# Layer-1 retention value projection regrouped into 512-column, half-contraction weight tiles, with its loads, PSUM banks, evictions and semaphores

A Trainium2 kernel in raw Bass, reviewed for correctness before it was run.

## The reference

~~~python
import math
import jax, jax.numpy as jnp
from jax import lax
import numpy as np
D_MODEL = 1024
BATCH = 1
SEQ = 256
DEPTH = 2
N_MIXERS = 2
N_DIFF = (DEPTH + 1) // 2
N_RET = DEPTH // 2
DA_HEADS = 8
DA_HEAD_DIM = 64
DA_V_DIM = 2 * DA_HEAD_DIM
Q_BLOCK = 128
RET_HEADS = 4
RET_DK = 256
RET_DV = 512
RET_CHUNK = 128
N_EXPERTS = 64
TOP_K = 8
N_GROUPS = 8
TOPK_GROUPS = 4
EXPERT_FF = 256
SHARED_FF = 256
ROUTED_SCALE = 2.5
DISPATCH_BLOCK = 128
EPS = 1e-6
kernel_name = "hybrid_diffattn_retnet_moe_adaln"
def rmsnorm(x, g):
    xf = x.astype(jnp.float32)
    y = xf * lax.rsqrt(jnp.mean(xf * xf, axis=-1, keepdims=True) + EPS)
    return (y * g.astype(jnp.float32)).astype(x.dtype)
def alibi_slopes(n_heads):
    return 2.0 ** (-8.0 * jnp.arange(1, n_heads + 1, dtype=jnp.float32) / n_heads)
def diff_attention(xn, w_in, w_out, lq1, lk1, lq2, lk2, subln_g, layer_idx):
    B, S, _ = xn.shape
    H, dh, dv = DA_HEADS, DA_HEAD_DIM, DA_V_DIM
    proj = xn @ w_in
    q, k, v = jnp.split(proj, [2 * H * dh, 4 * H * dh], axis=-1)
    q = q.reshape(B, S, 2 * H, dh).transpose(0, 2, 1, 3) * (dh ** -0.5)
    k = k.reshape(B, S, 2 * H, dh).transpose(0, 2, 1, 3)
    v = v.reshape(B, S, H, dv).transpose(0, 2, 1, 3)
    lam_init = 0.8 - 0.6 * math.exp(-0.3 * layer_idx)
    lam = (jnp.exp(jnp.sum(lq1.astype(jnp.float32) * lk1.astype(jnp.float32)))
           - jnp.exp(jnp.sum(lq2.astype(jnp.float32) * lk2.astype(jnp.float32))) + lam_init)
    slopes2 = jnp.repeat(alibi_slopes(H), 2)
    n_blk = S // Q_BLOCK
    q_blocks = q.reshape(B, 2 * H, n_blk, Q_BLOCK, dh).transpose(2, 0, 1, 3, 4)
    kpos = jnp.arange(S)
    def one_block(args):
        qb, b_idx = args
        qpos = b_idx * Q_BLOCK + jnp.arange(Q_BLOCK)
        dist = (qpos[:, None] - kpos[None, :]).astype(jnp.float32)
        s = jnp.einsum('bhqd,bhkd->bhqk', qb, k).astype(jnp.float32) - slopes2[:, None, None] * dist
        s = jnp.where(dist >= 0, s, -jnp.inf)
        p = jax.nn.softmax(s, axis=-1).reshape(B, H, 2, Q_BLOCK, S)
        a = p[:, :, 0] - lam * p[:, :, 1]
        return jnp.einsum('bhqk,bhkv->bhqv', a.astype(v.dtype), v)
    o = lax.map(one_block, (q_blocks, jnp.arange(n_blk)))
    o = o.transpose(1, 0, 3, 2, 4).reshape(B, S, H, dv)
    o = rmsnorm(o, subln_g) * (1.0 - lam_init)
    return o.reshape(B, S, H * dv) @ w_out
def retention(xn, w_in, w_out, gn_g):
    B, S, _ = xn.shape
    H, dk, dv, C = RET_HEADS, RET_DK, RET_DV, RET_CHUNK
    n_c = S // C
    proj = (xn @ w_in).astype(jnp.float32)
    q, k, v, g = jnp.split(proj, [H * dk, 2 * H * dk, 2 * H * dk + H * dv], axis=-1)
    q = q.reshape(B, n_c, C, H, dk).transpose(1, 0, 3, 2, 4)
    k = k.reshape(B, n_c, C, H, dk).transpose(1, 0, 3, 2, 4) * (dk ** -0.5)
    v = v.reshape(B, n_c, C, H, dv).transpose(1, 0, 3, 2, 4)
    log_g = jnp.log1p(-(2.0 ** (-5.0 - jnp.arange(H, dtype=jnp.float32))))
    idx = jnp.arange(C, dtype=jnp.float32)
    diff = idx[:, None] - idx[None, :]
    decay = jnp.where(diff >= 0, jnp.exp(log_g[:, None, None] * jnp.maximum(diff, 0.0)), 0.0)
    zeta = jnp.exp(log_g[:, None] * (C - 1 - idx))
    xi = jnp.exp(log_g[:, None] * (idx + 1))
    g_c = jnp.exp(log_g * C)
    def step(R, inp):
        qc, kc, vc = inp
        inner = jnp.einsum('bhid,bhjd->bhij', qc, kc) * decay
        o = (jnp.einsum('bhij,bhjv->bhiv', inner, vc)
             + jnp.einsum('bhid,bhdv->bhiv', qc, R) * xi[:, :, None])
        R = g_c[:, None, None] * R + jnp.einsum('bhjd,bhjv->bhdv', kc * zeta[:, :, None], vc)
        return R, o
    R0 = jnp.zeros((B, H, dk, dv), jnp.float32)
    _, o = lax.scan(step, R0, (q, k, v))
    o = o.transpose(1, 0, 3, 2, 4).reshape(B, S, H, dv)
    o = rmsnorm(o, gn_g.reshape(H, dv))
    y = jax.nn.silu(g) * o.reshape(B, S, H * dv)
    return y.astype(xn.dtype) @ w_out
def moe(xm, router_w, router_b, w1, w3, w2, s_w1, s_w3, s_w2):
    B, S, D = xm.shape
    T = B * S
    E, K, BLK = N_EXPERTS, TOP_K, DISPATCH_BLOCK
    xt = xm.reshape(T, D)
    scores = jax.nn.sigmoid((xt @ router_w).astype(jnp.float32))
    choice = scores + router_b.astype(jnp.float32)
    grp = choice.reshape(T, N_GROUPS, E // N_GROUPS)
    grp_score = lax.top_k(grp, 2)[0].sum(-1)
    _, grp_idx = lax.top_k(grp_score, TOPK_GROUPS)
    grp_mask = jax.nn.one_hot(grp_idx, N_GROUPS, dtype=jnp.float32).sum(1) > 0
    choice = jnp.where(jnp.repeat(grp_mask, E // N_GROUPS, axis=1), choice, -jnp.inf)
    _, top_idx = lax.top_k(choice, K)
    top_w = jnp.take_along_axis(scores, top_idx, axis=1)
    top_w = top_w / jnp.sum(top_w, axis=-1, keepdims=True) * ROUTED_SCALE
    A = T * K
    flat_e = top_idx.reshape(A).astype(jnp.int32)
    flat_tok = jnp.arange(A, dtype=jnp.int32) // K
    flat_w = top_w.reshape(A)
    order = jnp.argsort(flat_e)
    e_s, tok_s, w_s = flat_e[order], flat_tok[order], flat_w[order]
    counts = jnp.bincount(flat_e, length=E).astype(jnp.int32)
    starts = jnp.cumsum(counts) - counts
    pad_counts = (counts + BLK - 1) // BLK * BLK
    pad_ends = jnp.cumsum(pad_counts)
    pad_starts = pad_ends - pad_counts
    dest = pad_starts[e_s] + jnp.arange(A, dtype=jnp.int32) - starts[e_s]
    n_blocks = -(-A // BLK) + E
    P = n_blocks * BLK
    buf_tok = jnp.full((P,), T, jnp.int32).at[dest].set(tok_s)
    buf_w = jnp.zeros((P,), jnp.float32).at[dest].set(w_s)
    blk_e = jnp.minimum(jnp.searchsorted(pad_ends, jnp.arange(n_blocks, dtype=jnp.int32) * BLK,
                                         side='right'), E - 1)
    x_pad = jnp.concatenate([xt, jnp.zeros((1, D), xt.dtype)], axis=0)
    def blk_step(acc, inp):
        tok, wgt, e = inp
        xb = x_pad[tok]
        h = jax.nn.silu(xb @ w1[e]) * (xb @ w3[e])
        yb = (h @ w2[e]) * wgt[:, None].astype(xb.dtype)
        return acc.at[tok].add(yb), None
    acc0 = jnp.zeros((T + 1, D), xt.dtype)
    acc, _ = lax.scan(blk_step, acc0,
                      (buf_tok.reshape(n_blocks, BLK), buf_w.reshape(n_blocks, BLK), blk_e))
    shared = (jax.nn.silu(xt @ s_w1) * (xt @ s_w3)) @ s_w2
    return (acc[:T] + shared).reshape(B, S, D)
def setup_inputs(seed: int = 0) -> dict:
    key = jax.random.key(seed)
    ks = jax.random.split(key, 25)
    D, F, SF, E = D_MODEL, EXPERT_FF, SHARED_FF, N_EXPERTS
    nrm = lambda k, shape, s: jax.random.normal(k, shape, jnp.float32) * s
    gain = lambda k, shape: 1.0 + 0.02 * jax.random.normal(k, shape, jnp.float32)
    ret_in = 2 * RET_HEADS * RET_DK + 2 * RET_HEADS * RET_DV
    return {
        "x": nrm(ks[0], (BATCH, SEQ, D), 1.0),
        "c": nrm(ks[1], (BATCH, D), 1.0),
        "norm_mix": gain(ks[2], (DEPTH, D)),
        "norm_ffn": gain(ks[3], (DEPTH, D)),
        "ada_w": nrm(ks[4], (DEPTH, D, 6 * D), 0.5 * D ** -0.5),
        "ada_b": nrm(ks[5], (DEPTH, 6 * D), 0.02),
        "da_w_in": nrm(ks[6], (N_DIFF, D, 6 * DA_HEADS * DA_HEAD_DIM), D ** -0.5),
        "da_w_out": nrm(ks[7], (N_DIFF, DA_HEADS * DA_V_DIM, D), (DA_HEADS * DA_V_DIM) ** -0.5),
        "da_lq1": nrm(ks[8], (N_DIFF, DA_HEAD_DIM), 0.1),
        "da_lk1": nrm(ks[9], (N_DIFF, DA_HEAD_DIM), 0.1),
        "da_lq2": nrm(ks[10], (N_DIFF, DA_HEAD_DIM), 0.1),
        "da_lk2": nrm(ks[11], (N_DIFF, DA_HEAD_DIM), 0.1),
        "da_subln": gain(ks[12], (N_DIFF, DA_V_DIM)),
        "ret_w_in": nrm(ks[13], (N_RET, D, ret_in), D ** -0.5),
        "ret_w_out": nrm(ks[14], (N_RET, RET_HEADS * RET_DV, D), (RET_HEADS * RET_DV) ** -0.5),
        "ret_gn": gain(ks[15], (N_RET, RET_HEADS * RET_DV)),
        "router_w": nrm(ks[16], (DEPTH, D, E), D ** -0.5),
        "router_b": nrm(ks[17], (DEPTH, E), 0.01),
        "exp_w1": nrm(ks[18], (DEPTH, E, D, F), D ** -0.5),
        "exp_w3": nrm(ks[19], (DEPTH, E, D, F), D ** -0.5),
        "exp_w2": nrm(ks[20], (DEPTH, E, F, D), F ** -0.5),
        "sh_w1": nrm(ks[21], (DEPTH, D, SF), D ** -0.5),
        "sh_w3": nrm(ks[22], (DEPTH, D, SF), D ** -0.5),
        "sh_w2": nrm(ks[23], (DEPTH, SF, D), SF ** -0.5),
        "final_norm": gain(ks[24], (D,)),
    }
def reference(x, c, norm_mix, norm_ffn, ada_w, ada_b, da_w_in, da_w_out, da_lq1, da_lk1,
              da_lq2, da_lk2, da_subln, ret_w_in, ret_w_out, ret_gn, router_w, router_b,
              exp_w1, exp_w3, exp_w2, sh_w1, sh_w3, sh_w2, final_norm):
    for i in range(DEPTH):
        mod = jax.nn.silu(c) @ ada_w[i] + ada_b[i]
        sh_a, sc_a, g_a, sh_f, sc_f, g_f = jnp.split(mod[:, None, :], 6, axis=-1)
        h = rmsnorm(x, norm_mix[i]) * (1.0 + sc_a) + sh_a
        j = i // N_MIXERS
        if i % N_MIXERS == 0:
            y = diff_attention(h, da_w_in[j], da_w_out[j], da_lq1[j], da_lk1[j],
                               da_lq2[j], da_lk2[j], da_subln[j], i)
        else:
            y = retention(h, ret_w_in[j], ret_w_out[j], ret_gn[j])
        x = x + g_a * y
        h = rmsnorm(x, norm_ffn[i]) * (1.0 + sc_f) + sh_f
        x = x + g_f * moe(h, router_w[i], router_b[i], exp_w1[i], exp_w3[i], exp_w2[i],
                          sh_w1[i], sh_w3[i], sh_w2[i])
    return rmsnorm(x, final_norm)
_drawn_inputs = setup_inputs
def setup_inputs(seed=0):
    import zlib
    import numpy as np
    out = dict(_drawn_inputs(seed))
    spreads = {}
    factors = {'da_lk1': 4.382, 'da_lq2': 4.776, 'ret_gn': 6.727, 'final_norm': 2.847}
    for name, (base, spread) in spreads.items():
        noise = np.random.default_rng([zlib.crc32(name.encode()), seed]).standard_normal(out[name].shape)
        drawn = base * np.exp(spread * noise) if base else spread * noise
        out[name] = __import__('jax').numpy.asarray(drawn.astype(out[name].dtype))
    for name, factor in factors.items():
        out[name] = (out[name] * factor).astype(out[name].dtype)
    return out
~~~

## The kernel before

This version passed the check below.

Parts that the change does not touch are left out, as marked.

~~~python
import math
from contextlib import ExitStack
import concourse.bass as bass
from concourse import mybir
F32 = mybir.dt.float32
BF16 = mybir.dt.bfloat16
F32R = mybir.dt.float32r
I32 = mybir.dt.int32
ALU = mybir.AluOpType
ACT = mybir.ActivationFunctionType
AX_X = mybir.AxisListType.X
P = 128
EPS = 1e-6
RING = 12
TW = 2048
SLOTS = 64
DA_HEADS, DA_DH = 8, 64
RET_HEADS, RET_DK = 4, 256
GROUPS, TOPG, TOPK = 8, 4, 8
ROUTED_SCALE = 2.5
FAR = 1e30
FIRST = 65536.0
LATER = [(0, 2), (0, 3), (0, 4), (1, 0), (1, 1), (1, 3), (1, 4), (0, 5), (1, 2), (1, 5)]
BESIDE = {3: 0, 6: 1, 9: 2, 10: 3}
# ... lines 25 to 42 left out
def trunk(nc, x, c, norm_mix, norm_ffn, ada_w, ada_b, da_w_in, da_w_out, da_lq1, da_lk1, da_lq2, da_lk2,
          da_subln, ret_w_in, ret_w_out, ret_gn, router_w, router_b, exp_w1, exp_w3, exp_w2,
          sh_w1, sh_w3, sh_w2, final_norm, out):
    _, T, D = x.shape
    TC, KD = T // P, D // P
    E = router_w.shape[2]
    PAIRS = E // 2
    STEPS = PAIRS // 2
    BIG_RANKS = ((0, 2, 0), (2, 5, 8), (5, 6, 4), (6, 10, 14), (10, 11, 6), (11, STEPS, 22))
    NH = D // 512
    LAM_INIT = 0.8 - 0.6 * math.exp(-0.3 * 0)
    DEPTH = 2
    DA_ITEMS = 2 * DA_HEADS
# ... lines 56 to 59 left out
    with ExitStack() as ctx:
        def sb(name, shape, dt=F32):
            return ctx.enter_context(nc.sbuf_tensor(name, shape, dt))
        def sb2(name, width):
            with nc.sbuf_tensor(name + "_r", [P, width], F32R) as as_f32r:
                pass
            return sb(name, [P, width]), as_f32r
        def sem(name):
            return ctx.enter_context(nc.semaphore(name))
        ring, ring_r = zip(*(sb2(f"ring{i}", 2 * TW) for i in range(RING // 2)))
        X = sb("X", [P, TC, D])
# ... lines 71 to 108 left out
        banks = [ctx.enter_context(nc.psum_tensor(f"bank{i}", [P, 512], F32)) for i in range(8)]
        mod_dram = nc.dram_tensor("mod_dram", [DEPTH, 6, D], F32, kind="Internal").ap()
# ... lines 111 to 143 left out
        first_high = (mods_r[:, 3 * D:5 * D], HH_r[:, 0:2 * D], arena_r[:, 10240:12288])
        def high_of(key):
            kind, l, i = key
            return first_high[i] if (kind, l) == ("mix_in", 1) and i < 3 else high[kind, l][i % 2]
        rw_hi = arena_r[:, 8192:9216].rearrange("p (k m) -> p k m", k=KD)
        rw_lo = arena_r[:, 9216:10240].rearrange("p (k m) -> p k m", k=KD)
# ... lines 150 to 154 left out
        S = arena_r[:, 5120:5376]
# ... lines 156 to 197 left out
        rk = arena[:, 5672:5676]
        third = [HH[:, 0:TW], HH[:, TW:2 * TW], mods[:, 0:TW], mods[:, TW:2 * TW], arena[:, 10240:10240 + TW], arena[:, 6784:6784 + TW]]
        third_w13 = [HH[:, :], mods[:, 0:2 * TW]]
        landed = [sem(f"landed{i}") for i in range(RING)]
        third_in = [sem(f"third_in{t}") for t in range(6)]
        tiles_used = sem("tiles_used")
        c_in, consts_in, late_consts_in, x_in = sem("c_in"), sem("consts_in"), sem("late_consts_in"), sem("x_in")
        rows0_in, rowsA_in, rowsB_in = sem("rows0_in"), sem("rowsA_in"), sem("rowsB_in")
        row2_1_in, row5_1_in = sem("row2_1_in"), sem("row5_1_in")
        pool_consts, pool_step = sem("pool_consts"), sem("pool_step")
        rows_zero = sem("rows_zero")
        c_silu, cb_ready = sem("c_silu"), sem("cb_ready")
        ada_done, bank_rows_read, rows_ready, row0_ready = (
            sem(n) for n in ("ada_done", "bank_rows_read", "rows_ready", "row0_ready"))
        mod_T_in = [sem(f"mod_T_in{n}") for n in range(4)]
        w_hi, w_lo, rw_rounded, rw_split, oT_full, oT_hi, oT_split = (
            sem(n) for n in ("w_hi", "w_lo", "rw_rounded", "rw_split", "oT_full", "oT_hi", "oT_split"))
        rows0_turned, rows_stored = sem("rows0_turned"), sem("rows_stored")
        gates_in, gate1_in, last_gain = sem("gates_in"), sem("gate1_in"), sem("last_gain")
        eps_set, sumsq, root, h_ready, h_turned, hT_act, hT_dve, hT_rounded, hT_split = (
            sem(n) for n in ("eps_set", "sumsq", "root", "h_ready", "h_turned", "hT_act", "hT_dve", "hT_rounded", "hT_split"))
        proj_done, proj_out = sem("proj_done"), sem("proj_out")
        scored, s_ready, exp_done, a_ready, a_turned, aT_ready, pv_done, o_ready = (
            sem(n) for n in ("scored", "s_ready", "exp_done", "a_ready", "a_turned", "aT_ready", "pv_done", "o_ready"))
        o_meansq, o_root, o_normed, o_turned, oT_unused = (
            sem(n) for n in ("o_meansq", "o_root", "o_normed", "o_turned", "oT_ready"))
        o_sumsq = sem("o_sumsq")
        lam_sums, lam_exp = sem("lam_sums"), sem("lam_exp")
        decay_arg, decay_exp, decay_ready = sem("decay_arg"), sem("decay_exp"), sem("decay_ready")
        out_done, first_rows_out, x_new = sem("out_done"), sem("first_rows_out"), sem("x_new")
        part_hi, rest_ready, part_mid, parts_ready = (sem(n) for n in ("part_hi", "rest_ready", "part_mid", "parts_ready"))
        scoresT_ready, weights_ready = sem("scoresT_ready"), sem("weights_ready")
        logits_done, scores_ready, chosen_ready, ranks_done, route_ready = (
            sem(n) for n in ("logits_done", "scores_ready", "chosen_ready", "ranks_done", "route_ready"))
        at_rank_ready, experts_placed, limits_ready = (sem(n) for n in ("at_rank_ready", "experts_placed", "limits_ready"))
        sh_gate, sh_up, sh_silu, sh_ready, sh_down = (sem(n) for n in ("sh_gate", "sh_up", "sh_silu", "sh_ready", "sh_down"))
        U = [{n: sem(f"{n}{l}") for n in (
            "cols_ready", "onehot_ready", "wsel_ready", "gathered", "xg_lo", "xg_hi", "w_turned", "S_turned", "w_ready", "up_done", "silu_done",
            "eh_ready", "eh_turned", "ehT_ready", "combined", "S_ready", "down0", "down1", "y_hi", "bank0_read",
            "bank1_read")}
            for l in range(DEPTH)]
        routed_done = sem("routed_done")
        dve_step = sem("dve_step")
        written = sem("written")
        def tile_src(key):
            kind, l, i = key
            if kind == "ada":
                s, q = i // 4, i % 4
                return ada_w[l].rearrange("(p k) n -> p k n", k=KD)[:, 2 * q:2 * q + 2, s * D:(s + 1) * D]
            if kind == "mix_in":
                w, at = (da_w_in[0], MIX0[i]) if l == 0 else (ret_w_in[0], i)
                return w.rearrange("(p k) n -> p k n", k=KD)[:, :, at * 256:(at + 1) * 256]
            if kind == "mix_out":
                w = (da_w_out if l == 0 else ret_w_out)[0]
                return w[i * 256:(i + 1) * 256, :].rearrange("(b p) n -> p b n", p=P)
            w = (sh_w1, sh_w3, sh_w2)[i][l]
            return w.rearrange("(p k) n -> p k n", k=KD) if i < 2 else w.rearrange("(p b) n -> p b n", b=2)
        def slot(n):
            return ring[n % RING // 2][:, (n % 2) * TW:(n % 2 + 1) * TW]
        def slot_r(n):
            return ring_r[n % RING // 2][:, (n % 2) * TW:(n % 2 + 1) * TW]
        def tile_in(n):
            return slot(n).rearrange("p (k n) -> p k n", k=KD)
        def tile_out(n):
            return slot(n).rearrange("p (b n) -> p b n", b=2)
        def arrived(eng, n):
            eng.wait_ge(landed[n % RING], 16 * loads[n])
        turns = [("proj", i) for i in range(3)]
        for i in range(3, 12):
            turns.append(("proj", i))
            if i in BESIDE:
                turns.append(("ada", BESIDE[i]))
        turns += [("ada", k) for k in range(4, 7)]
        proj0_bank = {i: banks[7 * (n % 2)] for n, (kind, i) in enumerate(turns) if kind == "proj"}
        proj1_bank = {i: banks[3 + ((i + 3) % 4 if i < 16 else (i + 1) % 2)] for i in range(24)}
        ada_bank = {k: banks[7 * (n % 2)] for n, (kind, k) in enumerate(turns) if kind == "ada"}
        ada_bank.update({7: banks[4], 8: banks[4], 9: banks[4]})
        split = [("mix_in", 0, i) for i in range(12)] + [("mix_out", 0, i) for i in range(4)] + [("shared", 0, i) for i in range(2)]
        split += [("mix_in", 1, i) for i in range(24)] + [("mix_out", 1, i) for i in range(8)] + [("shared", 1, i) for i in range(2)]
        def parts_of(key):
            hi, lo = high_of(key), slot_r(where[key])
            if key[0] == "mix_out":
                return [a.rearrange("p (b n) -> p b n", b=2) for a in (hi, lo)]
            return [a.rearrange("p (k n) -> p k n", k=KD) for a in (hi, lo)]
        oT_bank = [banks[i] for i in (1, 2, 3, 0)]
        def early(t):
            return t.rearrange("p (c h) -> p c h", c=TC)[:, :, 0:DA_HEADS - 2]
        def last_heads(t):
            return t.rearrange("p (c h) -> p c h", c=TC)[:, :, DA_HEADS - 2:DA_HEADS]
        yT_bank = [banks[(1, 2, 7)[n % 3]] for n in range(2 * RET_HEADS)]
        block = ctx.enter_context(nc.Block())
        @block.sync
        def _(sp):
            def load(n, src):
                out_rows = order[n][0] in ("mix_out", "ada") or order[n][0:3:2] == ("shared", 2)
                sp.dma_start(tile_out(n) if out_rows else tile_in(n), src).then_inc(landed[n % RING], 16)
            def load_expert(l, buf, t, pair):
                w = (exp_w1, exp_w3, exp_w1, exp_w3, exp_w2, exp_w2)[t][l][bass.ds(pair[(0, 0, 1, 1, 0, 1)[t]], 1), :, :]
                place, done = (slot(MOE0[l] + 6 * buf + t), landed[(MOE0[l] + 6 * buf + t) % RING]) if buf < 2 else (third[t], third_in[t])
                if t < 4:
                    sp.dma_start(place.rearrange("p (k n) -> p k n", k=KD), w.rearrange("o (p k) n -> p (o k) n", k=KD)
                                 ).then_inc(done, 16)
                else:
                    sp.dma_start(place.rearrange("p (b n) -> p b n", b=2), w.rearrange("o (p b) n -> p (o b) n", b=2)
                                 ).then_inc(done, 16)
            def chosen_pair(first):
                return [sp.value_load(expert_at[0:1, bass.ds(first + j, 1)], min_val=0, max_val=E - 1) for j in range(2)]
            units = [sp.alloc_register(f"sp_units{l}") for l in range(DEPTH)]
            def passes_of(l, q):
                sp.reg_add(units[l], units[l], sp.value_load(npass[0:1, bass.ds(q, 1)], min_val=1, max_val=8))
            def pair_used(l, t, q):
                if t == 0:
                    passes_of(l, q)
                if t in (0, 4):
                    sp.wait_ge(U[l]["up_done" if t == 0 else "down1"], sp.snap(units[l], min_val=1, max_val=255))
            def behind_the_mixer(l):
                def first_buffers(ts):
                    for t in ts:
                        n = MOE0[l] + t
                        if order[n - RING][0] != "pad":
                            sp.wait_ge(tiles_used, sum(order[i][0] != "expert" for i in range(n - RING + 1)))
                        load_expert(l, t // 6, t % 6, (2 * (t // 6), 2 * (t // 6) + 1))
                first_buffers((0, 1, 2, 3, 4, 5, 6, 7, 11))
                sp.wait_ge(x_new, 4 * l + 2)
                load_expert(l, 2, 3, (4, 5))
                sp.wait_ge(sh_up, l + 1)
                for t in (2, 1, 4):
                    load_expert(l, 2, t, (4, 5))
                first_buffers((8, 9))
                sp.wait_ge(parts_ready, l + 1)
                load_expert(l, 2, 0, (4, 5))
                first_buffers((10,))
                sp.wait_ge(sh_down, l + 1)
                sp.wait_ge(weights_ready, l + 1)
                load_expert(l, 2, 5, (4, 5))
                sp.wait_ge(route_ready, l + 1)
            at = 0
            for l in range(DEPTH):
                for n in range(at, MOE0[l]):
                    m = n - RING
                    if m >= 0 and order[m][0] == "expert":
                        pair_used(l - 1, (n - at) % 6, PAIRS - 2 + (n - at) // 6)
                    if order[n][0] == "pad":
                        continue
                    if m >= 0 and order[m][0] != "expert":
                        sp.wait_ge(tiles_used, sum(order[i][0] != "expert" for i in range(m + 1)))
                    load(n, tile_src(order[n]))
                behind_the_mixer(l)
                sp.reg_mov(units[l], 0)
                with sp.Fori(0, PAIRS // 3 - 1) as it:
                    for buf in range(3):
                        for t in range(6):
# ... lines 350 to 531 left out
        def _(act):
# ... lines 533 to 535 left out
            nc.scalar.activation(cs[:, :], cT[:, :], ACT.Silu).then_inc(c_silu, 1)
            def release(k):
                act.sem_inc(tiles_used, k)
            norms = [0]
# ... lines 540 to 557 left out
            def evict_hT():
# ... lines 559 to 568 left out
                def round_high(m):
                    if m in by_act:
                        act.wait_ge(hT_act, (2 * n + 1 if n else 0) + by_act.index(m) + 1)
                    else:
                        act.wait_ge(hT_dve, (2 * n - 1 if n else 0) + by_dve.index(m) + 1)
                    nc.scalar.copy(hT_hi[:, 2 * m:2 * m + 2, :], hT_full[:, 2 * m:2 * m + 2, :]).then_inc(hT_rounded, 1)
                act.wait_ge(mod_T_in[n], 1 if n == 0 else 16)
                evict(0)
# ... lines 577 to 582 left out
                round_high(3)
            def round_w(*key):
                if key in split:
                    arrived(act, where[key])
                    nc.scalar.copy(high_of(key), slot(where[key])).then_inc(w_hi, 1)
            norm_stats()
            for hd in range(RET_HEADS):
# ... lines 590 to 595 left out
            proj = [0]
            def evict_proj(dst, func=None):
                act.wait_ge(proj_done, proj[0] + 1)
                bank = proj0_bank[proj[0]] if proj[0] < 12 else proj1_bank[proj[0] - 12]
                src = bank[:, :].rearrange("p (m t) -> p m t", m=2)
                if func is None:
                    nc.scalar.copy(dst, src).then_inc(proj_out, 1)
                else:
                    nc.scalar.activation(dst, src, func).then_inc(proj_out, 1)
                proj[0] += 1
                release(1)
# ... lines 607 to 610 left out
            def round_rw(l):
                act.wait_ge(late_consts_in, 16 * 5)
                act.wait_ge(rows_stored, 192)
                nc.scalar.copy(rw_hi, rw[:, :, :]).then_inc(rw_rounded, 1)
            def moe(l):
                norm_stats()
# ... lines 617 to 619 left out
                def part_high(tc):
                    nc.scalar.copy(parts[:, tc, 0, :], h[:, tc, :]).then_inc(part_hi, 1)
                part_high(0)
                nc.scalar.activation(lexp[:, 1:2], ident[:, 0:1], ACT.Sigmoid)
# ... lines 624 to 631 left out
                for tc in range(TC):
                    act.wait_ge(rest_ready, TC * l + tc + 1)
                    nc.scalar.copy(parts[:, tc, 1, :], h[:, tc, :]).then_inc(part_mid, 1)
                act.wait_ge(sh_down, l + 1)
                release(MOE0[l] - where["shared", l, 2])
# ... lines 637 to 640 left out
                with act.Fori(0, STEPS) as it:
                    for kind in range(2):
                        n = act.value_load(npass[0:1, bass.ds(it * 2 + kind, 1)], min_val=1, max_val=(4, 8)[kind])
                        F = (256, P)[kind]
                        with act.Fori(0, n):
# ... lines 646 to 657 left out
                            for b in range(2 - kind):
                                act.wait_ge(u["eh_turned"], g * 2 + 1 + kind + b)
                                nc.scalar.copy(ehT[:, b, :], banks[2 - b][:, 0:P]).then_inc(u["ehT_ready"], 1 + kind)
                            for hf in range(NH):
                                act.wait_ge(u[f"down{hf}"], g + 1)
                                nc.scalar.copy(y[:, 0, 512 * hf:512 * hf + 512], banks[hf][:, :]).then_inc(u["y_hi"], 1)
                            act.reg_add(unit, unit, 1)
            def evict_aT(n):
                act.wait_ge(a_turned, n + 1)
                W = P * (1 + n % 2)
# ... lines 668 to 687 left out
            def exps(n):
                W = P * (1 + n % 2)
# ... lines 690 to 730 left out
            def round_oT(m):
                act.wait_ge(oT_full, m + 1)
                nc.scalar.copy(da_oT[:, 512 * m:512 * m + 512], oT_full_at[0][:, 512 * m:512 * m + 512]).then_inc(oT_hi, 1)
            evict_aT(13)
            exps(15)
# ... lines 736 to 759 left out
            mixer_out(0, 1)
            round_rw(0)
            round_w("shared", 0, 0)
            mixer_out(0, 2)
            mixer_out(0, 3)
            moe(0)
            round_w("mix_in", 1, 0)
            norm_stats()
            evict_hT()
            round_w("mix_in", 1, 1)
            act.wait_ge(ada_done, 2 + 8 + 1)
            nc.scalar.copy(raw2_1, ada_bank[8][:, 0:256]).then_inc(bank_rows_read, 1)
            def evict_proj1(i):
                if i < 4:
                    evict_proj(qT[:, 2 * i:2 * i + 2, :])
                    if i == 0:
                        release(4)
                elif i < 8:
                    if i == 4:
                        act.wait_ge(rows_stored, 320)
                    evict_proj(kT[:, 2 * (i - 4):2 * (i - 4) + 2, :])
                elif i < 16:
                    evict_proj(ret_v[:, :, 256 * (i - 8):256 * (i - 7)])
                else:
                    evict_proj(ret_sg[:, 2 * (i - 16):2 * (i - 16) + 2, :], ACT.Silu)
                round_w("mix_in", 1, i + 2)
            def keep_head(hd):
                for qb in range(TC):
                    n = 2 * hd + qb
                    act.wait_ge(pv_done, DA_ITEMS + n + 1)
                    if n >= 1:
                        act.wait_ge(o_sumsq, DA_ITEMS + n)
                    nc.scalar.activation(ret_junk, banks[5 + qb][:, :], ACT.Square, accum_out=ss[:, n:n + 1]).then_inc(o_sumsq, 1)
                    nc.scalar.copy(ret_o[:, qb, hd, :], banks[5 + qb][:, :]).then_inc(o_ready, 1)
            def round_yT(hd):
                act.wait_ge(oT_full, 4 + 4 * (hd + 1))
                nc.scalar.copy(ret_yT[:, :, hd, :], oT_full_at[1][:, 1024 * hd:1024 * hd + 1024].rearrange("p (c d) -> p c d", c=2)
                               ).then_inc(oT_hi, 1)
            for i in range(16):
                evict_proj1(i)
            keep_head(0)
            evict_proj1(16)
            keep_head(1)
            keep_head(2)
# ... lines 804 to 835 left out
        def _(pe):
            def ada(l, s, bank, ks=range(KD)):
                tiles = [where["ada", l, 4 * s + q] for q in range(4)]
                for k in ks:
                    if k % 2 == 0:
                        arrived(pe, tiles[k // 2])
                    for q in range(4):
                        ins = nc.tensor.matmul(bank[32 * q:32 * q + 32, :],
                                               cb[:, k, :], tile_out(tiles[k // 2])[:, k % 2, 256 * q:256 * q + 256],
                                               start=(k == 0), stop=(k == KD - 1))
                if k == KD - 1:
                    ins.then_inc(ada_done, 1)
            norms = [0]
            def turn_h():
                for tc in range(TC):
                    pe.wait_ge(h_ready, TC * norms[0] + tc + 1)
                    for m in range(4):
                        for kk in range(2):
                            ins = nc.tensor.transpose(
                                banks[m][:, T * kk + P * tc:T * kk + P * tc + P],
                                h[:, tc, P * (2 * m + kk):P * (2 * m + kk + 1)], ident[:, :])
                        if tc == TC - 1:
                            ins.then_inc(h_turned, 1)
                norms[0] += 1
            def hT_there(k):
                if k % 2 == 0:
                    pe.wait_ge(hT_split, 4 * (norms[0] - 1) + k // 2 + 1)
            def product(out, a, b, first, last):
                for i, (x1, x2) in enumerate(((0, 0), (0, 1), (1, 0))):
                    ins = nc.tensor.matmul(out, a[x1], b[x2], start=(first and i == 0), stop=(last and i == 2),
                                           skip_group_check=True)
                return ins
            def w_there(*key):
                pe.wait_ge(w_lo, split.index(key) + 1)
            hTs = (hT_hi, hT_lo)
            proj = [0]
            def project_half(l, i, m, bank, token_major):
                ws = parts_of(("mix_in", l, i))
                for k in range(KD):
                    if i == 0 and m == 0:
                        hT_there(k)
                    if token_major:
                        a, b = [x[:, k, P * m:P * m + P] for x in hTs], [w[:, k, :] for w in ws]
                    else:
                        a, b = [w[:, k, P * m:P * m + P] for w in ws], [x[:, k, :] for x in hTs]
                    ins = product(bank[:, 256 * m:256 * m + 256], a, b, k == 0, k == KD - 1)
                return ins
            def project(l, i, token_major):
                w_there("mix_in", l, i)
                if proj[0] >= 16:
                    pe.wait_ge(proj_out, proj[0] - 3)
                bank = proj1_bank[i]
                project_half(l, i, 0, bank, token_major)
                project_half(l, i, 1, bank, token_major).then_inc(proj_done, 1)
                proj[0] += 1
            def mix_out(l, i, tiles, src):
                w_there("mix_out", l, i)
                ws = parts_of(("mix_out", l, i))
                pe.wait_ge(oT_split, (i + 1 if l == 0 else 4 + i // 2 + 1))
                if i < tiles - 1:
                    blocks = [(b, tc, hf) for b in range(2) for tc in range(TC) for hf in range(NH)]
                else:
                    blocks = [(b, tc, hf) for tc in range(TC) for hf in range(NH) for b in range(2)]
                for b, tc, hf in blocks:
                    ins = product(banks[4 + NH * tc + hf][:, :], src(2 * i + b, tc),
                                  [w[:, b, 512 * hf:512 * hf + 512] for w in ws], i == 0 and b == 0,
                                  i == tiles - 1 and b == 1)
                    if i == tiles - 1 and b == 1 and (tc, hf) != (TC - 1, NH - 1):
                        ins.then_inc(first_rows_out, 1)
                ins.then_inc(out_done, 1)
            def da_oT_of(ch, tc):
                return [x[:, T * ch + P * tc:T * ch + P * tc + P] for x in (da_oT, oT_lo[0])]
            def ret_yT_of(ch, tc):
                at = T * (ch % 2) + P * tc
                return [ret_yT[:, ch // 2 % 2, ch // 4, at:at + P], oT_lo[1][:, T * ch + P * tc:T * ch + P * tc + P]]
            def moe(l):
                k = (7, 9)[l]
# ... lines 913 to 916 left out
                for k in range(KD):
                    hT_there(k)
                    ins = product(banks[0][:, 0:T], (rw_hi[:, k, :], rw_lo[:, k, :]), [x[:, k, :] for x in hTs],
                                  k == 0, k == KD - 1)
                ins.then_inc(logits_done, 1)
                for i in range(2):
                    if i == 0:
# ... lines 924 to 927 left out
                        ins.then_inc(scores_ready, 1)
                    w_there("shared", l, i)
                    ws = [w.rearrange("p k (m b) -> p k b m", b=2) for w in parts_of(("shared", l, i))]
                    if i == 1:
                        pe.wait_ge(chosen_ready, l + 1)
                        nc.tensor.matmul(banks[3][:, 0:E], upper[:, :], mb[:, 0, :], start=True, stop=True)
                        nc.tensor.matmul(banks[3][:, E:2 * E], ones[:, :], mb[:, 0, :], start=True, stop=False)
                        nc.tensor.matmul(banks[3][:, E:2 * E], upper[:, :], mb[:, 1, :], start=False, stop=True)
                        for tc in range(TC):
                            nc.tensor.matmul(banks[3][0:E, 2 * E:3 * E], ones[:, 0:E], mb[:, tc, :],
# ... lines 938 to 942 left out
                    for b in range(2):
                        if i == 1 and b == 1:
                            pe.wait_ge(at_rank_ready, l + 1)
                            nc.tensor.matmul(banks[3][0:1, 4 * E:5 * E], expert_id[:, 0:1], at_rank, start=True, stop=True)
                            nc.tensor.matmul(banks[3][0:1, 5 * E:6 * E], count_own[:, 0:1], at_rank, start=True, stop=True
                                             ).then_inc(experts_placed, 1)
                        for k in range(KD):
                            ins = product(banks[i][:, 256 * b:256 * b + 256], [w[:, k, b, :] for w in ws],
                                          [x[:, k, :] for x in hTs], k == 0, k == KD - 1)
                    ins.then_inc((sh_gate, sh_up)[i], 1)
                pe.wait_ge(sh_ready, l + 1)
                arrived(pe, where["shared", l, 2])
                w = tile_out(where["shared", l, 2])
                for tc in range(TC):
                    for hf in range(NH):
                        for b in range(2):
                            ins = nc.tensor.matmul(banks[4 + NH * tc + hf][:, :], shT[:, b, P * tc:P * tc + P],
                                                   w[:, b, 512 * hf:512 * hf + 512], start=(b == 0), stop=False,
                                                   skip_group_check=True)
                ins.then_inc(sh_down, 1)
                u = U[l]
                def combine(tc, hf, last=False):
                    for r in range(2):
                        ins = nc.tensor.matmul(banks[4 + NH * tc + hf][:, :], S[:, P * tc:P * tc + P],
                                               y[:, r, 512 * hf:512 * hf + 512], start=False, stop=(last and r == 1),
                                               skip_group_check=True)
                    return ins
# ... lines 970 to 973 left out
                def step_of(it, nth):
                    for kind in range(2):
# ... lines 976 to 985 left out
                        W = P // len(lanes)
                        def arrived_now(t):
                            if p % 3 < 2:
                                pe.wait_ge(landed[(t0 + t) % RING], it * 32 + 16 * loads[t0 + t])
                            else:
                                pe.wait_ge(third_in[t], it * 32 + 16 * (10 * l + p // 3 + 1))
# ... lines 992 to 1091 left out
            def bank_read(n):
                if n >= 0:
                    kind, i = turns[n]
                    pe.wait_ge(proj_out if kind == "proj" else bank_rows_read, i + 1)
            def later(k):
                bank_read(turns.index(("ada", k)) - 2)
# ... lines 1098 to 1102 left out
            def second_half(i):
                project_half(0, i, 1, proj0_bank[i], i % 3 == 2).then_inc(proj_done, 1)
                proj[0] += 1
            def scores(n):
                hd, qb = n // 2, n % 2
                pe.wait_ge(proj_out, 3 * (n // 4) + 2)
                if n >= 2:
                    pe.wait_ge(s_ready, n - 1)
# ... lines 1111 to 1122 left out
            def attend(n):
                hd, qb = n // 2, n % 2
                pe.wait_ge(aT_ready, n + 1)
                pe.wait_ge(proj_out, 3 * (n // 4) + 3)
                for kb in range(1 + qb):
                    ins = nc.tensor.matmul(banks[5 + n % 2][:, T:T + P], da_aT[:, n % 2, kb, :], da_v[:, kb, P * hd:P * hd + P],
# ... lines 1129 to 1178 left out
            pe.wait_ge(o_normed, 1)
            turn_o(0)
            turn_a(15)
            turn_o(1)
            turn_o(2)
            attend(15)
            pe.wait_ge(o_ready, DA_ITEMS)
            pe.wait_ge(bank_rows_read, 7)
            for i in range(4):
                mix_out(0, i, 4, da_oT_of)
                if i == 0:
                    pe.wait_ge(o_normed, 2)
                    turn_o(3)
            moe(0)
            pe.wait_ge(x_new, 3)
            ada(*LATER[8], ada_bank[8][:, 0:256], range(KD // 2))
            turn_h()
            ada(*LATER[8], ada_bank[8][:, 0:256], range(KD // 2, KD))
            for i in range(16):
                if i == 2:
                    pe.wait_ge(bank_rows_read, 9)
                project(1, i, token_major=(i >= 8))
            def gate_half(j, m):
                i = 16 + j
                if m == 0:
                    w_there("mix_in", 1, i)
                    pe.wait_ge(proj_out, 12 + i - 1)
                project_half(1, i, m, proj1_bank[i], False)
            def gate_tile(j):
                gate_half(j, 0)
                gate_end(j)
            def gate_end(j):
                project_half(1, 16 + j, 1, proj1_bank[16 + j], False).then_inc(proj_done, 1)
                proj[0] += 1
            def ret_scores(hd):
                if hd >= 1:
                    pe.wait_ge(s_ready, DA_ITEMS + hd)
                for kk in range(2):
                    nc.tensor.matmul(banks[0][:, 0:T], kT[:, 2 * hd + kk, 0:P], qT[:, 2 * hd + kk, :], start=(kk == 0), stop=(kk == 1))
                for kk in range(2):
                    ins = nc.tensor.matmul(banks[0][:, T:T + P], kT[:, 2 * hd + kk, P:T], qT[:, 2 * hd + kk, P:T],
                                           start=(kk == 0), stop=(kk == 1))
                ins.then_inc(scored, 1)
            def ret_attend(hd):
                pe.wait_ge(s_ready, DA_ITEMS + hd + 1)
                v = [ret_v[:, jb, 512 * hd:512 * hd + 512] for jb in range(2)]
                if hd == 0:
                    pe.wait_ge(proj_out, 28)
                else:
                    pe.wait_ge(o_ready, DA_ITEMS + 2 * hd)
                nc.tensor.matmul(banks[5][:, :], ret_s[:, 0:P], v[0], start=True, stop=True).then_inc(pv_done, 1)
                nc.tensor.matmul(banks[6][:, :], ret_s[:, P:T], v[0], start=True, stop=False)
                nc.tensor.matmul(banks[6][:, :], ret_s[:, T:T + P], v[1], start=False, stop=True).then_inc(pv_done, 1)
            def ret_turn(hd):
                for half in range(2):
                    n = 2 * hd + half
                    if n >= 3:
                        pe.wait_ge(oT_full, 4 + 2 * (n - 3) + 2)
                    for j in range(2):
                        d = P * (2 * half + j)
                        for tc in range(TC):
                            ins = nc.tensor.transpose(yT_bank[n][:, T * j + P * tc:T * j + P * tc + P],
                                                      ret_o[:, tc, hd, d:d + P], ident[:, :])
                    ins.then_inc(o_turned, 1)
            pe.wait_ge(proj_out, 12 + 8)
            ret_scores(0)
            gate_half(0, 0)
# ... lines 1246 to 1267 left out
            gate_tile(7)
            pe.wait_ge(proj_out, 35)
            pe.wait_ge(oT_full, 4 + 12)
            for i in range(2):
# ... lines 1272 to 1277 left out
        def _(dve):
# ... lines 1279 to 1286 left out
            norms = [0]
            def norm_root(last=False):
                n = norms[0]
                for tc in range(TC):
# ... lines 1291 to 1299 left out
                norms[0] += 1
            def low_part(*key):
                dve.wait_ge(w_hi, split.index(key) + 1)
                nc.vector.tensor_tensor(slot_r(where[key]), slot(where[key]),
                                        high_of(key), ALU.subtract).then_inc(w_lo, 1)
            def evict_hT():
                n = norms[0] - 1
# ... lines 1307 to 1338 left out
            def moe(l):
# ... lines 1340 to 1430 left out
                with dve.Fori(0, STEPS) as it:
                    for kind in range(2):
                        n = dve.value_load(npass[0:1, bass.ds(it * 2 + kind, 1)], min_val=1, max_val=(4, 8)[kind])
                        F, W = (256, P)[kind], (SLOTS, SLOTS // 2)[kind]
# ... lines 1435 to 1507 left out
            def finish_a(n):
                W = P * (1 + n % 2)
# ... lines 1510 to 1520 left out
            def mask_scores(n):
                hd, qb = n // 2, n % 2
                W = P * (1 + qb)
# ... lines 1524 to 1616 left out
            def gated_yT(hd):
                dve.wait_ge(proj_out, 28 + 2 * hd + 2)
                for ch in range(4 * hd, 4 * hd + 4):
                    dve.wait_ge(o_turned, 4 + ch // 2 + 1)
# ... lines 1621 to 1670 left out
_INS = ["x", "c", "norm_mix", "norm_ffn", "ada_w", "ada_b", "da_w_in", "da_w_out", "da_lq1", "da_lk1", "da_lq2",
        "da_lk2", "da_subln", "ret_w_in", "ret_w_out", "ret_gn", "router_w", "router_b", "exp_w1", "exp_w3",
        "exp_w2", "sh_w1", "sh_w3", "sh_w2", "final_norm"]
_OUTS = [((1, 256, 1024), "float32")]
def kernel(**inputs):
# ... lines 1676 to 1681 left out
    for name in _INS:
        a = _np.ascontiguousarray(inputs[name])
        arrays[f"in_{name}_dram"] = a
        args.append(nc.dram_tensor(f"in_{name}_dram", a.shape, _mybir.dt.from_np(a.dtype), kind="ExternalInput").ap())
    for i, (shape, dtype) in enumerate(_OUTS):
        dt = _mybir.dt.from_np(_np.dtype(dtype))
        args.append(nc.dram_tensor(f"out_{i}_dram", shape, dt, kind="ExternalOutput").ap())
# ... lines 1689 to 1693 left out
~~~

## The change

The eight weight tiles of the retention value projection change from 256 columns over the whole contraction to 512 columns over half of it, so each product streams 512 columns against one stationary block of tokens. Two consecutive tiles accumulate into a pair of whole PSUM banks, one per block of 128 tokens. The scalar engine evicts the first token block on the new `first_tokens` semaphore while the tensor engine finishes the second. Even tiles still advance `proj_out` and `tiles_used`, so the counts used by later stages stay the same.

~~~diff
--- before.py
+++ after.py
@@ -215,9 +215,9 @@
         rows0_turned, rows_stored = sem("rows0_turned"), sem("rows_stored")
         gates_in, gate1_in, last_gain = sem("gates_in"), sem("gate1_in"), sem("last_gain")
         eps_set, sumsq, root, h_ready, h_turned, hT_act, hT_dve, hT_rounded, hT_split = (
             sem(n) for n in ("eps_set", "sumsq", "root", "h_ready", "h_turned", "hT_act", "hT_dve", "hT_rounded", "hT_split"))
-        proj_done, proj_out = sem("proj_done"), sem("proj_out")
+        proj_done, proj_out, first_tokens = sem("proj_done"), sem("proj_out"), sem("first_tokens")
         scored, s_ready, exp_done, a_ready, a_turned, aT_ready, pv_done, o_ready = (
             sem(n) for n in ("scored", "s_ready", "exp_done", "a_ready", "a_turned", "aT_ready", "pv_done", "o_ready"))
         o_meansq, o_root, o_normed, o_turned, oT_unused = (
             sem(n) for n in ("o_meansq", "o_root", "o_normed", "o_turned", "oT_ready"))
@@ -238,13 +238,18 @@
             for l in range(DEPTH)]
         routed_done = sem("routed_done")
         dve_step = sem("dve_step")
         written = sem("written")
+        def wide(key):
+            return key[0:2] == ("mix_in", 1) and 8 <= key[2] < 16
         def tile_src(key):
             kind, l, i = key
             if kind == "ada":
                 s, q = i // 4, i % 4
                 return ada_w[l].rearrange("(p k) n -> p k n", k=KD)[:, 2 * q:2 * q + 2, s * D:(s + 1) * D]
+            if wide(key):
+                c, half = (i - 8) // 2, i % 2
+                return ret_w_in[0].rearrange("(p k) n -> p k n", k=KD)[:, 4 * half:4 * half + 4, 2048 + 512 * c:2560 + 512 * c]
             if kind == "mix_in":
                 w, at = (da_w_in[0], MIX0[i]) if l == 0 else (ret_w_in[0], i)
                 return w.rearrange("(p k) n -> p k n", k=KD)[:, :, at * 256:(at + 1) * 256]
             if kind == "mix_out":
@@ -259,8 +264,10 @@
         def tile_in(n):
             return slot(n).rearrange("p (k n) -> p k n", k=KD)
         def tile_out(n):
             return slot(n).rearrange("p (b n) -> p b n", b=2)
+        def tile_wide(n):
+            return slot(n).rearrange("p (k n) -> p k n", k=4)
         def arrived(eng, n):
             eng.wait_ge(landed[n % RING], 16 * loads[n])
         turns = [("proj", i) for i in range(3)]
         for i in range(3, 12):
@@ -277,8 +284,10 @@
         def parts_of(key):
             hi, lo = high_of(key), slot_r(where[key])
             if key[0] == "mix_out":
                 return [a.rearrange("p (b n) -> p b n", b=2) for a in (hi, lo)]
+            if wide(key):
+                return [a.rearrange("p (k n) -> p k n", k=4) for a in (hi, lo)]
             return [a.rearrange("p (k n) -> p k n", k=KD) for a in (hi, lo)]
         oT_bank = [banks[i] for i in (1, 2, 3, 0)]
         def early(t):
             return t.rearrange("p (c h) -> p c h", c=TC)[:, :, 0:DA_HEADS - 2]
@@ -289,9 +298,10 @@
         @block.sync
         def _(sp):
             def load(n, src):
                 out_rows = order[n][0] in ("mix_out", "ada") or order[n][0:3:2] == ("shared", 2)
-                sp.dma_start(tile_out(n) if out_rows else tile_in(n), src).then_inc(landed[n % RING], 16)
+                place = tile_out(n) if out_rows else tile_wide(n) if wide(order[n]) else tile_in(n)
+                sp.dma_start(place, src).then_inc(landed[n % RING], 16)
             def load_expert(l, buf, t, pair):
                 w = (exp_w1, exp_w3, exp_w1, exp_w3, exp_w2, exp_w2)[t][l][bass.ds(pair[(0, 0, 1, 1, 0, 1)[t]], 1), :, :]
                 place, done = (slot(MOE0[l] + 6 * buf + t), landed[(MOE0[l] + 6 * buf + t) % RING]) if buf < 2 else (third[t], third_in[t])
                 if t < 4:
@@ -777,10 +787,21 @@
                 elif i < 8:
                     if i == 4:
                         act.wait_ge(rows_stored, 320)
                     evict_proj(kT[:, 2 * (i - 4):2 * (i - 4) + 2, :])
+                elif i < 16 and i % 2 == 0:
+                    act.wait_ge(proj_done, proj[0] + 1)
+                    act.sem_inc(proj_out, 1)
+                    proj[0] += 1
+                    release(1)
                 elif i < 16:
-                    evict_proj(ret_v[:, :, 256 * (i - 8):256 * (i - 7)])
+                    c = (i - 8) // 2
+                    act.wait_ge(first_tokens, c + 1)
+                    nc.scalar.copy(ret_v[:, 0, 512 * c:512 * c + 512], proj1_bank[i - 1][:, :])
+                    act.wait_ge(proj_done, proj[0] + 1)
+                    nc.scalar.copy(ret_v[:, 1, 512 * c:512 * c + 512], proj1_bank[i][:, :]).then_inc(proj_out, 1)
+                    proj[0] += 1
+                    release(1)
                 else:
                     evict_proj(ret_sg[:, 2 * (i - 16):2 * (i - 16) + 2, :], ACT.Silu)
                 round_w("mix_in", 1, i + 2)
             def keep_head(hd):
@@ -886,8 +907,23 @@
                     pe.wait_ge(proj_out, proj[0] - 3)
                 bank = proj1_bank[i]
                 project_half(l, i, 0, bank, token_major)
                 project_half(l, i, 1, bank, token_major).then_inc(proj_done, 1)
+                proj[0] += 1
+            def project_wide(i):
+                w_there("mix_in", 1, i)
+                half = i % 2
+                if half == 0:
+                    pe.wait_ge(proj_out, proj[0] - 2)
+                ws = parts_of(("mix_in", 1, i))
+                for m in range(2):
+                    for kk in range(4):
+                        k = 4 * half + kk
+                        ins = product(proj1_bank[i - half + m][:, :], [x[:, k, P * m:P * m + P] for x in hTs],
+                                      [w[:, kk, :] for w in ws], k == 0, k == KD - 1)
+                    if half == 1 and m == 0:
+                        ins.then_inc(first_tokens, 1)
+                ins.then_inc(proj_done, 1)
                 proj[0] += 1
             def mix_out(l, i, tiles, src):
                 w_there("mix_out", l, i)
                 ws = parts_of(("mix_out", l, i))
@@ -1196,9 +1232,12 @@
             ada(*LATER[8], ada_bank[8][:, 0:256], range(KD // 2, KD))
             for i in range(16):
                 if i == 2:
                     pe.wait_ge(bank_rows_read, 9)
-                project(1, i, token_major=(i >= 8))
+                if i < 8:
+                    project(1, i, token_major=False)
+                else:
+                    project_wide(i)
             def gate_half(j, m):
                 i = 16 + j
                 if m == 0:
                     w_there("mix_in", 1, i)
~~~

## The check

The check is the build for the chip, then a run in the instruction-level simulator with its race detector on. The run must end, and the outputs must be finite and agree with the reference within bounds. The ways it can end:

A. it passes
B. a data race: two accesses to the same memory (SBUF, PSUM or DRAM) that nothing orders, a PSUM bank conflict among them
C. a semaphore race: a wait that different increments can meet, or an increment or clear that is not ordered with a wait and can change what the wait sees
D. deadlock or hang: instructions wait on each other for ever, whether the build finds the cycle, the simulator stops, or the run times out
E. NaN or inf turns up in an output or on the way
F. wrong values: finite, but they differ from the reference by more than the check allows
G. a read of memory that was never written or still holds another tile's data, or an access out of bounds
H. the build refuses the kernel: no space, an operand or instruction that the hardware rules do not allow, or a check of the builder such as low-precision accumulation
I. the chip stops the program with an error

## The review, before the run

**Layout and values.** For i = 8..15, c = (i-8)//2 is the head, and columns `2048 + 512 * c` begin at the v section. The `4 * half:4 * half + 4` slice uses the same `(p k)` split as hT, and `k = 4 * half + kk` selects the matching activation block. `[P, 4, 512]` fills the same 2048-word slot, so the flat `round_w` and `low_part` still match element for element. The eviction puts token block m in `ret_v[:, m, 512*c:...]`, which is what `ret_attend` reads. Safe.

**Accumulation.** `k == 0` starts each bank at the even tile and `k == KD - 1` stops it at the odd one. The two groups lie in different banks, and no other matmul comes between the two tiles. Each output is 512 fp32, exactly one bank. Safe.

**High and slot buffers.** `round_w("mix_in", 1, i + 2)` overwrites `high[i % 2]` only after ACT has waited on `proj_done` for tile i, in both new branches. `release(1)` follows the same wait, and the `tiles_used` totals do not change. Safe.

**Banks inside the loop.** `proj1_bank` for i = 4..15 is 6,3,4,5 repeating. Pairs 8/9 and 12/13 use banks 6 and 3; pairs 10/11 and 14/15 use banks 4 and 5.
- `pe.wait_ge(proj_out, proj[0] - 2)` is 18 at i=8 (tiles 4 and 5 evicted).
- It is 20 at i=10 (tiles 6 and 7), 22 at i=12 (pair 8/9) and 24 at i=14 (pair 10/11).

These are right if increments land in program order. The first copy of a pair has no increment, but the second follows it on the same engine and carries one.

**Leaving the loop.** This is the place that deserves the least trust. `proj_out` is 20 after i=7, 27 after i=14 and 28 after i=15. The increment to 27 used to come from the copy that emptied bank 4. It is now the bare `act.sem_inc(proj_out, 1)`, issued when only the first half of the contraction is done.

Bank 4 holds token block 0 of pair 14/15. It is read at i=15 by `nc.scalar.copy(ret_v[:, 0, ...], proj1_bank[i - 1][:, :])`.

The unchanged `gate_half(0, 0)` has i=16, and `proj1_bank[16]` is `banks[3 + 17 % 2]`, which is bank 4. Its guard `pe.wait_ge(proj_out, 12 + i - 1)` is 27, so it no longer covers that copy; 28 would.

Other possible orderings do not close it:
- `w_there("mix_in", 1, 16)` depends on `round_w(16)`, which ACT issues at the end of `evict_proj1(14)`, before the i=15 copies.
- `pe.wait_ge(proj_out, 12 + 8)` is older still.
- `ret_scores(0)` has no `s_ready` wait for head 0.
- `first_tokens` orders PE before ACT, the opposite direction.

PE may therefore start the gate product in bank 4 while ACT's read is unordered with it. In time the copy probably finishes during the 12 matmuls of the second token block, so values would likely survive. The Trainium skill's PSUM page says such an engine pair in one bank and quadrant must be guarded by a semaphore.

The later gates are sound. i=17 uses bank 3 with a wait of 28, and `ret_attend(0)` waits for 28 before banks 5 and 6 and before reading `ret_v`.

**Second suspicion.** `proj_out` now mixes increments attached to copies with sequencer increments. By the same page, a sequencer increment waits only for dispatch of earlier work. The one at i=8 waits for `proj_done` 21, which does not depend on the copy of tile 7. In principle it could supply the 20 that PE awaits at i=10, before that copy has left bank 5. A checker that separates sequencer from engine might call this a semaphore race, if no other wait already orders PE after that copy.

**Deadlock and build.** Each pair gives one `first_tokens` and two `proj_done`, against ACT waits of c+1 and consecutive counts. ACT needs nothing from PE that waits on ACT in a cycle. One extra semaphore brings the visible count to about 150, below the 256 on the core, of which some are reserved.

Chances: A 14%, B 56%, C 22%, D 2%, E 1%, F 2%, G 1%, H 1%, I 1%.

Forecast: B

## The result

The version failed with a data race.

~~~text
PsumBankConflict: PSUM bank conflict (core 0): PE WRITE(bank4) and the earlier Activation READ(bank4) both use PSUM bank 4, partitions 0-31, and nothing orders them: the earlier instruction is Activation instruction #475 and engine PE is only synchronized with Activation instructions through #474. Two engines may not access one 2048-byte PSUM bank within the same 32-partition quadrant at the same time, reads included and whether or not their bytes overlap (here partitions 0-127 on Activation and 0-127 on PE): the bank is one single-ported RAM per partition and the hardware does not arbitrate. On trn2 the NEFF runs to completion and NRT reports TRAINIUM_NC_ERROR_TYPE_PSUM_COLLISION (NRT_EXEC_COMPLETED_WITH_ERR, code 1004), a colliding read can return corrupted data and a colliding Activation or DVE write is mostly dropped; measured for every pairing of a PE write, an Activation read or write and a DVE read or write in one block, clean across quadrants and across banks. Order the two with a semaphore wait, or put them on different banks. (neuron-cc's scheduler fences such pairs, in a pass concourse does not run; Tile serializes the accesses to each PSUM bank.)
Prior Instruction I-2202 : ACT TensorCopy wait:S[first_tokens]>=4 out=[dt.float32@arena_set+5632:[[12288, 128], [1, 512]]] in=[dt.float32@bank4_set:[[512, 128], [1, 512]]] 
Current Instruction I-5982 :  PE Matmult wait:S[proj_out]>=27 out=[dt.float32@bank4_set:[[512, 128], [1, 256]]] in=[dt.float32r@HH_r_set+2048:[[4096, 128], [1, 256]], dt.float32r@HH_r_set:[[4096, 128], [1, 128]]] start_tensor_calc=True stop_tensor_calc=False tile_size=(128, 128) tile_position=(0, 0) 
~~~

## The repair

A later version passed the same check. Against the failing version:

~~~diff
--- before.py
+++ after.py
@@ -784,25 +784,24 @@
                     evict_proj(qT[:, 2 * i:2 * i + 2, :])
                     if i == 0:
                         release(4)
                 elif i < 8:
                     if i == 4:
                         act.wait_ge(rows_stored, 320)
                     evict_proj(kT[:, 2 * (i - 4):2 * (i - 4) + 2, :])
                 elif i < 16 and i % 2 == 0:
                     act.wait_ge(proj_done, proj[0] + 1)
-                    act.sem_inc(proj_out, 1)
                     proj[0] += 1
                     release(1)
                 elif i < 16:
                     c = (i - 8) // 2
                     act.wait_ge(first_tokens, c + 1)
-                    nc.scalar.copy(ret_v[:, 0, 512 * c:512 * c + 512], proj1_bank[i - 1][:, :])
+                    nc.scalar.copy(ret_v[:, 0, 512 * c:512 * c + 512], proj1_bank[i - 1][:, :]).then_inc(proj_out, 1)
                     act.wait_ge(proj_done, proj[0] + 1)
                     nc.scalar.copy(ret_v[:, 1, 512 * c:512 * c + 512], proj1_bank[i][:, :]).then_inc(proj_out, 1)
                     proj[0] += 1
                     release(1)
                 else:
                     evict_proj(ret_sg[:, 2 * (i - 16):2 * (i - 16) + 2, :], ACT.Silu)
                 round_w("mix_in", 1, i + 2)
             def keep_head(hd):
                 for qb in range(TC):
~~~

## Which parts matter

Each of these was run through the same check:

- only the part of the repair at lines 793 to 793 (from `act.sem_inc(proj_out, 1)`) of the failing version: deadlocked ("DeadlockException: Deadlock detected! / simulate(): machine quiescent with 41 timeline(s) still parked — deadlock: /   core 0 I-1410: parked on SemWait { wait: SyncWait { sync_type: semaphore, id: 135, ant_name: Some("rows_ready"), wait_mode: sem_ge_imm, wait_value: Some(10), wait_reg: None }, receive_overhead_ns: 8 }")
- only the part of the repair at lines 799 to 799 (from `nc.scalar.copy(ret_v[:, 0, 512 * c:512 * c + 512], proj1_bank[i - 1][:`) of the failing version: failed with a data race, as before

## Why

**The fault.** In the even branch of `evict_proj1`, `act.sem_inc(proj_out, 1)` raises `proj_out` without emptying any bank. In the odd branch, the copy that empties the first token block, `nc.scalar.copy(ret_v[:, 0, 512 * c:512 * c + 512], proj1_bank[i - 1][:, :])`, raises nothing. The total per pair stays two, but the first increment of each pair no longer says that a bank is free.

**The arithmetic.**
- `proj_out` is 20 after i=7. Tiles 8 to 13 bring it to 26, and the bare increment at i=14 makes it 27.
- At i=15, c is 3, so the first copy waits for `first_tokens` >= 4 and reads `proj1_bank[14]`. That is `banks[3 + 17 % 4]`, bank 4. This is the tool's prior instruction.
- `gate_half(0, 0)` has i=16 and uses `banks[3 + 17 % 2]`, also bank 4. Its wait, `pe.wait_ge(proj_out, 12 + i - 1)`, is 27. This is the tool's current instruction, with `wait:S[proj_out]>=27`.

The value 27 is therefore reached before ACT comes to the copy of bank 4.

**Why the other wait does not help.** `w_there("mix_in", 1, i)` for i=16 leads back through DVE's `low_part` to ACT's `round_w` of tile 16. That copy ends `evict_proj1(14)`, directly in front of the i=15 copy in ACT's order. This fits the message that PE is synchronized only through #474 while the copy is #475, though the report does not name #474.

**The repair.** It deletes the bare increment and attaches one to the first token block's copy. Both increments of a pair now come from copies that empty banks. The count 26 stands after the third pair, and 27 can come only from the copy of bank 4 at i=15. The unchanged wait of 27 again means that bank 4 is free. This is a cure: the ordering is real, and the wait of 28 at the next gate and in `ret_attend(0)` still means that both copies are done.

**Both lines are needed, as the partial runs show.**

Deletion alone leaves one increment per pair, and the run deadlocked. The code gives this order:
- PE's `project_wide(14)` waits for `proj_out` >= 24 before its matmuls.
- ACT reaches only 23 at the end of `evict_proj1(13)`. It then waits in `evict_proj1(14)` for `proj_done` >= 27.
- PE would give that increment at the end of `project_wide(14)`. Each waits for the other.

The printed part of the tool's message shows another parked wait, on `rows_ready`, so this cycle is read from the code.

The added increment alone leaves three per pair: 23 after pair 8/9, 26 after pair 10/11, and 27 from the bare increment at i=12. The gate's wait is then met even earlier and the race remains, as that run reported.

The 512-column layout, the accumulation across two tiles, the loads and `first_tokens` are unchanged by the repair. Raising the gate's wait to 28 for i=16 alone should also order the pair (not run).

**Not settled.** The run reported this one fault, so it does not show whether a later instruction would also have been reported.

## On a chip

Yes, potentially: the Trainium skill's PSUM page says that a TensorE write overlapping a ScalarE read in one bank and quadrant raises `PSUM_COLLISION` (status 1004) and mostly gives the reader wrong data, here head 3's values for the first 128 tokens. Whether they overlap depends on timing: in the code, twelve matmuls of the second token block and the four of `ret_scores(0)` lie between the `first_tokens` increment and the gate product, so the copy may usually finish first. No chip run is shown.

## The review in hindsight

The review found the fault and forecast the right letter. The deciding step was to leave the loop and ask what each value of `proj_out` still meant to unchanged waiters: "The increment to 27 used to come from the copy that emptied bank 4." It then computed that `proj1_bank[16]` is bank 4, and showed that `w_there` for tile 16 reaches back only to `round_w` at the end of `evict_proj1(14)`.

One flaw is real. Its second suspicion says that the bare increment at i=8 could supply the 20 that PE awaits at i=10 before tile 7's copy has left bank 5, and does not look at the other wait there. By the review's own `w_there` argument the bank is protected there: `project_wide(10)` first waits for `w_there("mix_in", 1, 10)`, which depends on `round_w` of tile 10 at the end of `evict_proj1(8)`, behind the copy of tile 7 on the same engine. That line answers the suspicion, which rested on no other wait ordering PE after that copy. The suspicion did not change the forecast.

## What to carry to other kernels

When a change keeps a semaphore's totals but moves which instruction gives each increment, recheck every waiter, the unchanged ones after the loop included, and name the instruction that supplies the exact value it waits for. An increment that releases a PSUM bank belongs on the instruction that last reads that bank, on a later compute instruction or a drain of the same engine, or behind a wait that covers that read. Such an increment should be moved, not only removed or only added: here removal alone deadlocked, and the addition alone left the race.
